# A change to a kernel

A Trainium2 kernel in raw Bass. Each change is traced through the code before it is run; then its result is given, and at the end why.

## The inputs

From the reference program:

~~~python
D_MODEL = 1024
BATCH = 1
SEQ = 256
DEPTH = 2
MEM_LEN = 256
NORM_EPS = 1e-6
SWA_Q_HEADS = 8
SWA_KV_HEADS = 2
SWA_HEAD_DIM = 64
SWA_WINDOW = 128
SWA_BLOCK = 128
ROPE_THETA = 150000.0
MOBA_HEADS = 8
MOBA_HEAD_DIM = 64
MOBA_BLOCK = 256
MOBA_TOPK = 3
MOBA_Q_CHUNK = 64
SSD_D_INNER = D_MODEL
SSD_HEAD_DIM = 64
SSD_HEADS = SSD_D_INNER // SSD_HEAD_DIM
SSD_GROUPS = 2
SSD_D_STATE = 128
SSD_CONV = 4
SSD_CHUNK = 128
DT_MIN = 0.001
DT_MAX = 0.1
X_HEADS = 4
X_HEAD_DIM = D_MODEL // X_HEADS
D_FF = 4 * D_MODEL
N_BRANCH = 3
SWA_Q_W = SWA_Q_HEADS * SWA_HEAD_DIM
SWA_KV_W = SWA_KV_HEADS * SWA_HEAD_DIM
MOBA_W = MOBA_HEADS * MOBA_HEAD_DIM
SSD_BC_W = SSD_GROUPS * SSD_D_STATE
SSD_XBC_W = SSD_D_INNER + 2 * SSD_BC_W
IN_SIZES = (SWA_Q_W, SWA_KV_W, SWA_KV_W, MOBA_W, MOBA_W, MOBA_W, SSD_D_INNER, SSD_XBC_W, SSD_HEADS)
D_IN_PROJ = sum(IN_SIZES)
kernel_name = 'hybrid_swa_moba_ssd_gated_block'
~~~

The reference program's inputs, by name, type and shape:

~~~text
x: float32 [1, 256, 1024]
mem: float32 [1, 256, 1024]
positions: int32 [1, 256]
norm_mix: float32 [2, 1024]
w_in: float32 [2, 1024, 4880]
w_gate: float32 [2, 1024, 3072]
b_gate: float32 [2, 3072]
swa_sinks: float32 [2, 8]
conv_w: float32 [2, 4, 1536]
conv_b: float32 [2, 1536]
dt_bias: float32 [2, 16]
a_log: float32 [2, 16]
d_skip: float32 [2, 16]
ssd_norm: float32 [2, 1024]
w_br_swa: float32 [2, 512, 1024]
w_br_moba: float32 [2, 512, 1024]
w_br_ssd: float32 [2, 1024, 1024]
w_mix_out: float32 [2, 1024, 1024]
norm_cross: float32 [2, 1024]
norm_mem: float32 [2, 1024]
w_cq: float32 [2, 1024, 1024]
w_ckv: float32 [2, 1024, 2048]
w_co: float32 [2, 1024, 1024]
norm_mlp: float32 [2, 1024]
w_up: float32 [2, 1024, 4096]
w_down: float32 [2, 4096, 1024]
final_norm: float32 [1024]
~~~

## The kernel

This version passes the check below. Parts that the changes do not touch are left out, as marked.

~~~python
import math
from contextlib import ExitStack
import numpy as np
import concourse.bass as bass
from concourse import mybir
F32 = mybir.dt.float32
F32R = mybir.dt.float32r
I32 = mybir.dt.int32
ALU = mybir.AluOpType
ACT = mybir.ActivationFunctionType
AX = mybir.AxisListType
P = 128
D = 1024
SEQ = 256
DEPTH = 2
KT = D // P
TT = SEQ // P
EPS = 1e-6
HD = 64
HEADS = 8
SWA_KV = 2
SSD_HEADS = 16
SSD_GROUPS = 2
ROPE_THETA = 150000.0
X_HEADS = 4
D_FF = 4 * D
FF_BLOCKS = D_FF // 512
NEG = -1.0e30
ATT_SCALE = HD ** -0.5
X_SCALE = (D // X_HEADS) ** -0.5
C_QA, C_KVA, C_QB, C_KB, C_VB, C_Z, C_XBC, C_DT = 0, 512, 768, 1280, 1792, 2304, 3328, 4864
PC_NORM = [0, 16, 8, 24]
PC_SSDN, PC_CONVW, PC_CONVB, PC_BGATE, PC_ROWS = 32, 40, 88, 100, 124
PC_DTB, PC_EXPA, PC_DSKIP, PC_SINK, PC_ALL = 124, 140, 156, 172, 180
RING = 3
def make_units():
    units = []
    def unit(kind, orient, weight, row, k_tiles, col, cols, act, index, part=0, first=True, last=True):
        units.append(dict(kind=kind, orient=orient, weight=weight, row=row, kt=k_tiles, col=col, cols=cols,
                          act=act, index=index, first=first, last=last, opens=len(units) - part))
    def stripe_b(kind, weight, col, cols, act, j, k_tiles=(4, 4)):
        for part, kt in enumerate(k_tiles):
            unit(kind, "B", weight, P * sum(k_tiles[:part]), kt, col, cols, act, j, part, part == 0,
                 part == len(k_tiles) - 1)
    def stripes_b(kind, weight, col, act, n):
        for j in range(n):
            stripe_b(kind, weight, col + 512 * j, 512, act, j)
    def stripes_a(kind, weight, col, act, n):
        for j in range(n):
            unit(kind, "A", weight, 0, 8, col + 256 * j, 256, act, j)
    def xbc(j):
        unit("xbc", "A", "w_in", 0, 8, C_XBC + 256 * j, 256, "h", j)
# ... lines 53 to 77 left out
    def up(f):
        for j in range(2):
            unit("up", "A", "w_up", 0, 8, 512 * f + 256 * j, 256, "hf", 2 * f + j)
    def down(f):
        for j in range(2):
            unit("down", "B", "w_down", 512 * f, 4, 512 * j, 512, "relu", 2 * f + j, 0,
                 f == 0, f == FF_BLOCKS - 1)
# ... lines 85 to 90 left out
UNITS = make_units()
NU = len(UNITS)
assert NU % RING == 0
def first_of(kind, index=0):
    return next(u for u, w in enumerate(UNITS) if w["kind"] == kind and w["index"] == index)
U_QA, U_KVA, U_VB = (first_of(k) for k in ("qa", "kva", "vb"))
U_XBC = [first_of("xbc", j) for j in range(6)]
U_Z = [first_of("z", j) for j in range(2)]
U_SWA = U_KVA + 2
U_GATE, U_BRA, U_BRB, U_BRC, U_MIX = (first_of(k) for k in ("gate", "branch_a", "branch_b", "branch_c", "mix"))
U_KX, U_QX, U_VX, U_CO, U_UP = (first_of(k) for k in ("kx", "qx", "vx", "co", "up"))
JOB_SLOT0 = U_SWA + 2
NJOBS = 24
SSD_JOB0, SSD_PAUSE = 16, 2
def job_slot(n):
    return JOB_SLOT0 + n + (SSD_PAUSE if n >= SSD_JOB0 else 0)
def job_at(s):
    return next((n for n in range(NJOBS) if job_slot(n) == s), -1)
SWA_T_SLOT = U_SWA + 1
DT_SLOT = U_VB + 1
ACS_SLOT, BTOK_SLOT, CB_SLOT, STATES_SLOT = U_XBC[3] + 2, U_XBC[4] + 3, U_XBC[5] + 4, U_XBC[5] + 6
XS_SLOTS = (U_Z[1] + 1, U_XBC[5] + 3)
MEM_SQUARE_SLOT, MEM_SCALE_SLOT = U_BRC + 1, U_BRC + 2
NORM_TURN_SLOT = {1: U_MIX, 2: U_QX - 2}
GROUPS = {U_QA: 2, U_CO + 2: 2, NU - 3: 3}
GROUP_ENDS = [u + n - 1 for u, n in GROUPS.items()]
GROUPED = [u + i for u, n in GROUPS.items() for i in range(n)]
CROSS_SLOT0 = U_QX + 1
def job_of(n):
    return n // 8, (n % 8) // 4, n % 4
S_HEAD = SEQ + 4
def head_of(j, i):
    return 2 * j + i
CLOSINGS = [(3, 0, 0, 0), (7, 0, 1, 0), (11, 1, 0, 0), (15, 1, 1, 0),
            (17, 2, 0, 0), (19, 2, 0, 1), (21, 2, 1, 0), (23, 2, 1, 1)]
CLOSE_SLOT = [job_slot(c[0]) + 2 for c in CLOSINGS]
ATTENTION_CLOSINGS, INNER_CLOSINGS, OUTER_CLOSINGS = (0, 1, 2, 3), (6, 7), (4, 5)
TURN_SLOT = [s + (2 if i in INNER_CLOSINGS else 1) for i, s in enumerate(CLOSE_SLOT)]
INNER_SLOTS = (ACS_SLOT, BTOK_SLOT, CB_SLOT) + XS_SLOTS + tuple(TURN_SLOT[i] for i in INNER_CLOSINGS)
assert len(set(INNER_SLOTS)) == len(INNER_SLOTS)
SB_, TB_, OB_, YB_ = 4, 5, 6, 7
def unit_banks(u, w):
    if w["kind"] == "down":
        return [("down", 2 * (w["index"] % 2) + t) for t in range(TT)]
    if w["orient"] == "B":
        return [(w["opens"], t) for t in range(TT)]
    if w["kind"] == "up":
        return [(u, m) for m in range(2)]
    return [(u, i) for i in range(w["cols"] // 256)]
# ... lines 140 to 162 left out
    for i, (_, branch, tile, group) in enumerate(CLOSINGS):
# ... lines 164 to 185 left out
    def use(bank, key):
        where[key] = (bank, uses[bank])
        uses[bank] += 1
# ... lines 189 to 191 left out
        for key in unit_banks(u, w):
# ... lines 193 to 199 left out
        for bank, key in slot_banks(u):
            use(bank, key)
    return where, uses
BANK_OF, BANK_USES = make_banks()
class Signal:
    def __init__(self, sem, per_layer, credit=0):
        self.sem, self.per_layer, self.credit = sem, per_layer, credit
    def at(self, l, n):
        assert n + self.credit > 0
        return self.sem, l * self.per_layer + (n + self.credit)
class Steps:
    def __init__(self, eng, sem):
        self.eng, self.sem, self.n = eng, sem, 0
    def mark(self, ins):
        ins.then_inc(self.sem, 1)
        self.n += 1
    def settle(self):
        self.eng.wait_ge(self.sem, self.n)
    def link(self, ins):
        self.mark(ins)
        self.settle()
def trunk(nc, a, out):
    ctx = ExitStack()
    with ctx:
        top = [-(-nc.sbuf_base // 64) * 64]
        def at(name, shape, dtype, offset):
            return nc.alloc_sbuf_tensor_at(name, shape, dtype, offset=offset)
        def region(n_bytes):
            offset = top[0]
            top[0] += n_bytes
            assert top[0] <= nc.sbuf_usable_end, top[0]
            return offset
        def keep(name, shape, dtype=F32):
            size = int(np.prod(shape[1:])) * 4
            return at(name, shape, dtype, region(-(-size // 32) * 32))
# ... lines 235 to 278 left out
        s_sb = keep("s_sb", [P, 2, 2 * S_HEAD])
        pT_sb = keep("pT_sb", [P, 2, 512])
# ... lines 281 to 292 left out
        mask_ssd = keep("mask_ssd", [P, P])
# ... lines 294 to 300 left out
        pos_f = keep("pos_f", [P, TT])
        angles = pT_sb[:, 0, 0:2 * TT * HD // 2].rearrange("p (s t n) -> p s t n", s=2, t=TT)
        pool_c = keep("pool_c", [P, 7, 2])
        mark_act = keep("mark_act", [P, 2])
        sq = keep("sq", [P, 5, 2])
        ms = keep("ms", [P, 5, 2])
        rstd = keep("rstd", [P, 5, 2])
        neg_max = keep("neg_max", [P, 2, 2 * HEADS])
        row_max = keep("row_max", [P, 2])
        den = keep("den", [P, 2, 2 * HEADS])
        mark_pool = keep("mark_pool", [P, 16])
        mark_sb = keep("mark_sb", [P, 17])
        rden = keep("rden", [P, 2, 2])
        sp = keep("sp", [P, 6, TT * SSD_HEADS])
        dt_sb = keep("dt_sb", [P, TT, SSD_HEADS])
        a_dt = keep("a_dt", [P, TT, SSD_HEADS])
        acs = keep("acs", [P, TT, SSD_HEADS])
        decay = keep("decay", [P, 2, SSD_HEADS])
        ssq = keep("ssq", [P, 1])
        sms = keep("sms", [P, 1])
        srstd = keep("srstd", [P, 1])
        sq_last = keep("sq_last", [P, TT, 2])
        xmax = keep("xmax", [P, 2])
        xden = keep("xden", [P, 2])
        psum = ctx.enter_context(nc.psum_tensor("psum", [P, 8, 512], F32))
        def sem(name):
            return ctx.enter_context(nc.semaphore(name))
        loads = [2 if w["kind"] == "kva" else 1 for w in UNITS]
        raw_loaded = [Signal(sem(f"raw_loaded{i}"), 16 * sum(loads[i::RING])) for i in range(RING)]
        mem_loaded = Signal(sem("mem_loaded"), 16)
# ... lines 331 to 345 left out
        masked = Signal(sem("masked"), 16, 1)
        exp_done = Signal(sem("exp_done"), NJOBS)
        weighed = Signal(sem("weighed"), 8)
        values_done = Signal(sem("values_done"), NJOBS)
        rden_made, probs_scaled = Signal(sem("rden_made"), SSD_JOB0), Signal(sem("probs_scaled"), SSD_JOB0)
        conv_done = Signal(sem("conv_done"), 6)
        conv_tanh = Signal(sem("conv_tanh"), 6)
        xbc_ready = Signal(sem("xbc_ready"), 6)
        z_tanh = Signal(sem("z_tanh"), 4)
        sp_arg = Signal(sem("sp_arg"), 1)
        sp_exp = Signal(sem("sp_exp"), 1)
        adt_ready = Signal(sem("adt_ready"), 1)
        acs_turned = Signal(sem("acs_turned"), 1)
        acs_stored = Signal(sem("acs_stored"), 16)
        acs_spread = Signal(sem("acs_spread"), 16 * 8)
        decays_made = Signal(sem("decays_made"), 8)
        decay_arg = Signal(sem("decay_arg"), 1)
        decay_exp = Signal(sem("decay_exp"), 1)
        xdec_ready = Signal(sem("xdec_ready"), 1)
        ssd_y = Signal(sem("ssd_y"), 4)
        ssd_sq = Signal(sem("ssd_sq"), 4)
        ssd_rstd = Signal(sem("ssd_rstd"), 4, 1)
        ssd_yn = Signal(sem("ssd_yn"), 4, 1)
        close_hi = Signal(sem("close_hi"), 8)
        mg_ready = Signal(sem("mg_ready"), 4)
        mg_hi = Signal(sem("mg_hi"), 4)
        mg_lo = Signal(sem("mg_lo"), 4)
# ... lines 373 to 394 left out
        def norm_place(l, n, b):
            return 4 * n + ((0, 2, 1, 3)[b] if (l, n) == (0, 0) else b) + 1
        def bank(key):
            return psum[:, BANK_OF[key][0], :]
        def is_free(l, key):
            b, k = BANK_OF[key]
            return bank_free[b], l * BANK_USES[b] + (k + 1)
        def is_full(l, key):
            b, k = BANK_OF[key]
            return bank_full[b], l * FULLS[b] + (FULL_OF[key] + 1)
        def is_read(l, key):
            b, k = BANK_OF[key]
            return bank_free[b], l * BANK_USES[b] + (k + 2)
        def wait_lo(eng, l, u):
            if u % NU == 0:
                eng.wait_ge(*lo_first.at(l, 2))
            else:
                eng.wait_ge(*lo_ready.at(l, u))
        def x_left(eng, l, t):
            if l == 0:
                eng.wait_ge(x_loaded[t], 16)
                return
            for j in range(2):
                b, k = BANK_OF[("down", 2 * j + t)]
                assert k == BANK_USES[b] - 1
                eng.wait_ge(bank_free[b], l * BANK_USES[b] + 1)
        def wait_read(eng, l, keys):
            last = {}
            for key in keys:
                b, k = BANK_OF[key]
                if b not in last or k > BANK_OF[last[b]][1]:
                    last[b] = key
            for key in last.values():
                eng.wait_ge(*is_read(l, key))
        def free(key):
            return bank_free[BANK_OF[key][0]]
        def full(key):
            return bank_full[BANK_OF[key][0]]
        FULL_OF, FULLS = {}, [0] * 8
        for key, (b, k) in sorted(BANK_OF.items(), key=lambda kv: (kv[1][0], kv[1][1])):
# ... lines 435 to 440 left out
        acs_rows = nc.dram_tensor("acs_rows", (DEPTH, TT, SSD_HEADS * P), F32, kind="Internal").ap()
# ... lines 442 to 445 left out
        def prev_user(u):
            return u - RING
        def unit_bank(u, i):
            return unit_banks(u, UNITS[u])[i]
        def wide(ap, n):
            return ap.unsqueeze(2).to_broadcast([P, ap.shape[1], n])
        @block.sync
        def _(sp):
            for l in range(DEPTH):
                for u, w in enumerate(UNITS):
                    if u == U_BRC + 3:
                        sp.wait_ge(*ssd_y.at(l, 4))
                        sp.dma_start(mem_sb[:], a["mem"].rearrange("b (t p) d -> p (b t) d", p=P))\
                          .then_inc(mem_loaded.sem, 16)
                    if u == ACS_SLOT + RING + 1:
                        sp.wait_ge(*acs_turned.at(l, 1))
                        sp.dma_start(acs_rows[l].rearrange("t (h p) -> h t p", p=P),
                                     acsT[:].rearrange("h (t p) -> h t p", p=P)).then_inc(acs_stored.sem, 16)
                    n = job_at(u - RING + 1)
                    if n >= SSD_JOB0:
                        if n == SSD_JOB0:
                            sp.wait_ge(*acs_stored.at(l, 16))
                        if n < SSD_JOB0 + 2:
                            sp.wait_ge(*values_done.at(l, n - 1))
                        else:
                            sp.wait_ge(*decays_made.at(l, n - 1 - SSD_JOB0))
                        _, t, j = job_of(n)
                        sp.dma_start(pT_sb[:, n % 2, :], acs_rows[l, t, 4 * j * P:4 * (j + 1) * P]
                                     .partition_broadcast(P)).then_inc(acs_spread.sem, 16)
                    if l == 0 and u == RING:
                        for name, r0, n in (("norm_cross", 8, 8), ("norm_mem", 16, 8), ("norm_mlp", 24, 8),
                                            ("ssd_norm", PC_SSDN, 8), ("conv_b", PC_CONVB, 12),
                                            ("b_gate", PC_BGATE, 24)):
                            sp.dma_start(rows[r0:r0 + n, :, :], a[name].rearrange("l (k p) -> k l p", p=P))\
                              .then_inc(par_loaded, 16)
                        sp.dma_start(rows[PC_CONVW:PC_CONVB, :, :],
                                     a["conv_w"].rearrange("l t (c p) -> (t c) l p", p=P)).then_inc(par_loaded, 16)
                        for name, c0, n in (("dt_bias", PC_DTB, SSD_HEADS), ("a_log", PC_EXPA, SSD_HEADS),
                                            ("d_skip", PC_DSKIP, SSD_HEADS), ("swa_sinks", PC_SINK, HEADS)):
                            sp.dma_start(cols[:, :, c0:c0 + n], a[name].partition_broadcast(P))\
                              .then_inc(heads_loaded, 16)
                    n = w["kt"] * w["cols"]
                    if u >= RING:
                        wait_lo(sp, l, prev_user(u))
                    else:
                        sp.wait_ge(*lo_ready.at(l, prev_user(u) + 1))
                    dst = raw[:, u % RING, 0:n].rearrange("p (k n) -> p k n", n=w["cols"])
                    src = weights[w["weight"]][l, w["row"]:w["row"] + w["kt"] * P, :]
                    src = src.rearrange("(k p) n -> p k n", p=P)
                    n = w["cols"]
                    if (l, u) == (0, 0):
                        for t in range(TT):
                            sp.dma_start(x_sb[:, t, :], a["x"][0, t * P:(t + 1) * P, :]).then_inc(x_loaded[t], 16)
                    if l == 0 and u < 2:
                        sp.dma_start(dst[:, 0:2, :], src[:, 0:2, w["col"]:w["col"] + n])\
# ... lines 501 to 508 left out
                    sp.dma_start(dst[:, :, 0:n], src[:, :, w["col"]:w["col"] + n])\
                      .then_inc(raw_loaded[u % RING].sem, 16)
            sp.wait_ge(*unit_done.at(DEPTH - 1, U_CO))
            sp.dma_start(gain[:], a["final_norm"].partition_broadcast(P)).then_inc(gain_loaded, 16)
            for t in range(TT):
                sp.wait_ge(fin_ready, t + 1)
                sp.dma_start(out[0, t * P:(t + 1) * P, 0:512], h_tok[:, t, 0:512]).then_inc(stored, 16)
            sp.wait_ge(stored, 16 * 2 * TT)
        @block.gpsimd
        def _(pool):
            POOL_CONSTANTS = (1.0 / D, SSD_GROUPS / D, EPS, -0.5, X_SCALE ** -2 / D, X_SCALE ** -2 * EPS, -1.0)
            NORM_CONSTANTS = ((1.0 / D, EPS, 3), (1.0 / D, EPS, 3), (X_SCALE ** -2 / D, X_SCALE ** -2 * EPS, 3),
# ... lines 521 to 536 left out
            def select(ap, step, base, channel, op, fill):
                pool.affine_select(out=ap, in_=ap, pattern=[[step, P]], compare_op=op, fill=fill, base=base,
                                   channel_multiplier=channel).then_inc(const_made, 1)
# ... lines 540 to 544 left out
            def step(sem, value, ins):
                ins.then_inc(sem, 1)
                pool.wait_ge(sem, value)
            def norm(n, t0, t1, mean_made, made):
                mean, eps, power = NORM_CONSTANTS[n]
                ts = slice(t0, t1)
                step(*mean_made, pool.tensor_scalar(ms[:, n, ts], sq[:, n, ts], mean, eps, ALU.mult, ALU.add))
                pool.tensor_tensor(rstd[:, n, ts], ms[:, n, ts], pool_c[:, power, ts], ALU.pow).then_inc(made, 1)
            def weigh(l, n):
                _, c, q = job_of(n)
                if n == SSD_JOB0:
                    pool.wait_ge(*is_read(l, ("cb",)))
                pool.wait_ge(*exp_done.at(l, n + 1))
                i = SSD_GROUPS * c + q // 2
                s = s_sb[:, n % 2, 0:512].rearrange("p (h k) -> p h k", k=P)
                pool.tensor_tensor(s, s, cbT[:, i:i + 1, :].to_broadcast([P, 4, P]), ALU.mult)\
                    .then_inc(weighed.sem, 1)
            for l in range(DEPTH):
# ... lines 563 to 565 left out
                pool.wait_ge(*decay_exp.at(l, 1))
                pool.wait_ge(*acs_stored.at(l, 16))
                pool.wait_ge(*is_read(l, ("xs", 1, 0)))
                pool.tensor_tensor(xdec[:].rearrange("p (h d) -> p h d", d=HD),
# ... lines 570 to 588 left out
        NCONST = 16
        NPAR = 16 * 7
        @block.scalar
        def _(act):
            act.dma_start(rows[0:KT, :, :], a["norm_mix"].rearrange("l (k p) -> k l p", p=P)).then_inc(mix_loaded, 16)
            act.dma_start(pos_i[:], a["positions"].rearrange("b (t p) -> p (b t)", p=P),
                          allow_slow_non_contiguous=True).then_inc(pos_loaded, 16)
            act.dma_start(inv_f[:], inv.ap()[0].partition_broadcast(P)).then_inc(pos_loaded, 16)
            act.wait_ge(lo_ready.sem, RING)
            act.activation(mark_act[:], pool_c[:, 0, :], ACT.Square)
            def hi(l, u):
                w, slot = UNITS[u], u % RING
                n = w["kt"] * w["cols"]
                act.wait_ge(*raw_loaded[slot].at(l, 16 * sum(loads[slot:u + 1:RING])))
                act.wait_ge(*unit_done.at(l, prev_user(u) + 1))
                act.activation(w_hi[:, slot, 0:n], raw[:, slot, 0:n], ACT.Copy).then_inc(hi_ready.sem, 1)
            def hi_half(l, u, part):
                cs = slice(1024 * part, 1024 * (part + 1))
                act.wait_ge(*unit_done.at(l, prev_user(u) + 1))
                if l == 0 and part == 0:
                    act.wait_ge((raw_first, raw_second)[u], 16)
                else:
                    act.wait_ge(*raw_loaded[u].at(l, 16))
                act.activation(w_hi[:, u, cs], raw[:, u, cs], ACT.Copy)\
                   .then_inc(hi_ready.sem if part else (hi_first, hi_second)[u].sem, 1)
            def square(n, t, src, done):
                waste = xdec[:, 512 * t:512 * (t + 1)] if n in (1, 3) else tmp[:, t, :]
                act.activation(waste.bitcast(mybir.dt.bfloat16), src[:, t, :], ACT.Square,
                               accum_out=sq[:, n, t:t + 1]).then_inc(done, 1)
            def norm_gain_hi(l, n, banks=range(4)):
# ... lines 619 to 623 left out
                for b in banks:
# ... lines 625 to 637 left out
                    ins.then_inc(norm_hi.sem, 1)
            def out_of_bank(l, key, dst, src=None):
                src = bank(key) if src is None else src
                act.activation(dst, src, ACT.Copy).then_inc(free(key), 1)
            def two(ap):
                return ap.rearrange("p (k n) -> p k n", n=SEQ)
# ... lines 644 to 692 left out
            def relu_high(l, j):
                act.wait_ge(*relu_sq.at(l, j + 1))
                act.activation(relu_hi[:, (j // 2) % 2, 2 * (j % 2):2 * (j % 2) + 2, :], two(pT_sb[:, j % 2, :]),
                               ACT.Copy).then_inc(relu_h.sem, 1)
            def merged_hi(l, j):
                act.wait_ge(*mg_ready.at(l, j + 1))
                act.activation(act_hi[:, 2 * j:2 * j + 2, :], mg_sb[:, 2 * j:2 * j + 2, :], ACT.Copy, scale=0.5)\
                   .then_inc(mg_hi.sem, 1)
            def turned_probs(l, n):
                if not 0 <= n < 16:
                    return
                n_cols = 2 * (job_of(n)[1] + 1) * P
                act.wait_ge(*is_full(l, ("probsT", n)))
                if n >= 2:
                    act.wait_ge(*values_done.at(l, n - 1))
                out_of_bank(l, ("probsT", n), pT_sb[:, n % 2, 0:n_cols], bank(("probsT", n))[:, 0:n_cols])
            def exps(l, n):
                if not 0 <= n < NJOBS:
                    return
                branch, t, j = job_of(n)
                if branch == 2:
                    act.wait_ge(*decays_made.at(l, n - SSD_JOB0 + 1))
                    act.activation(s_sb[:, n % 2, 0:512], s_sb[:, n % 2, 0:512], ACT.Exp).then_inc(exp_done.sem, 1)
                    return
                act.wait_ge(*masked.at(l, n + 1))
                columns = (t + 1) * P + (branch == 0)
                for i in range(2):
                    h = HEADS * t + head_of(j, i)
                    s = s_sb[:, n % 2, i * S_HEAD:i * S_HEAD + columns]
                    ins = act.activation(s, s, ACT.Exp, bias=neg_max[:, branch, h:h + 1], scale=ATT_SCALE,
                                         accum_out=den[:, branch, h:h + 1])
                ins.then_inc(exp_done.sem, 1)
            def scale_probs(l, n):
                if not 0 <= n < SSD_JOB0:
                    return
                keys = (job_of(n)[1] + 1) * P
                act.wait_ge(*rden_made.at(l, n + 1))
                for i in range(2):
                    s = s_sb[:, n % 2, i * S_HEAD:i * S_HEAD + keys]
                    ins = act.activation(s, s, ACT.Copy, scale=rden[:, n % 2, i:i + 1])
                ins.then_inc(probs_scaled.sem, 1)
            def close_hi_part(l, i):
                _, branch, t, g = CLOSINGS[i]
                if branch < 2:
                    src = bank(("values", CLOSINGS[i][0] - 3))
                    act.wait_ge(*values_done.at(l, CLOSINGS[i][0] + 1))
                    dst = (ya_hi, yb_hi)[branch]
                    act.activation(dst[:, :, t * P:(t + 1) * P], src.rearrange("p (k n) -> p k n", n=P), ACT.Copy)\
# ... lines 741 to 744 left out
                if i == 4:
                    act.wait_ge(*values_done.at(l, 16))
                for k in range(4):
                    c = PC_SSDN + 4 * g + k
# ... lines 749 to 751 left out
            def cross_exps(l, h):
                act.wait_ge(*xmax_ready.at(l, h + 1))
                if h >= 2:
                    act.wait_ge(*is_full(l, ("xprobsT", h - 2)))
                act.wait_ge(*xprobs.at(l, h))
                for t in range(TT):
                    ins = act.activation(s_sb[:, h % 2, t * SEQ:(t + 1) * SEQ],
                                         bank(("xscore", h))[:, t * SEQ:(t + 1) * SEQ], ACT.Exp,
                                         bias=xmax[:, t:t + 1], scale=rstd[:, 2, t:t + 1],
                                         accum_out=xden[:, t:t + 1])
                ins.then_inc(free(("xscore", h)), 1)
            def cross_out_hi(l, h):
                act.wait_ge(*is_full(l, ("xvalues", h)))
                act.activation(o_hi[:, 2 * h:2 * h + 2, :], two(bank(("xvalues", h))), ACT.Copy)\
                   .then_inc(xo_hi.sem, 1)
# ... lines 767 to 792 left out
            def sines():
                act.wait_ge(angle_ready, 1)
                act.activation(cos2[:, :, 0:32], angles[:, 0], ACT.Sin).then_inc(sines_ready, 1)
                act.activation(sin2[:, :, 32:64], angles[:, 1], ACT.Sin).then_inc(sines_ready, 1)
                act.wait_ge(cols_turned, 2)
                act.wait_ge(cols_ready, 1)
                act.activation(half[:], cols[:, :, 0:PC_ROWS], ACT.Copy, scale=0.5).then_inc(half_ready, 1)
                act.wait_ge(half_ready, 1)
                act.wait_ge(heads_loaded, 16 * 4)
            start(0)
            for l in range(DEPTH):
                for u, w in enumerate(UNITS):
# ... lines 805 to 822 left out
                    if u == ACS_SLOT:
                        act.wait_ge(*decay_arg.at(l, 1))
                        act.activation(decay[:], decay[:], ACT.Exp).then_inc(decay_exp.sem, 1)
                    turned_probs(l, job_at(u - 1))
                    if u == STATES_SLOT:
# ... lines 828 to 843 left out
                    if w["kind"] == "z" and w["last"]:
                        exps(l, job_at(u))
                    if w["kind"] == "branch_c":
                        merged_hi(l, w["index"])
                    if u + RING < NU and w["kind"] != "xbc":
                        hi(l, u + RING)
                    if (l, u) == (0, U_QA + 1):
                        sines()
                    if w["kind"] == "up":
                        relu_high(l, w["index"])
                    if u == U_SWA:
                        act.wait_ge(*sp_arg.at(l, 1))
                        act.activation(sp[:, 1, :], sp[:, 0, :], ACT.Exp, scale=-1.0).then_inc(sp_exp.sem, 1)
                        act.activation(expa[:], cols[:, l, PC_EXPA:PC_DSKIP], ACT.Exp)\
                           .then_inc(a_exp.sem, 1)
                    if w["kind"] != "xbc" and not (w["kind"] == "z" and w["last"]):
                        exps(l, job_at(u))
                    if 0 <= h < X_HEADS:
                        cross_exps(l, h)
                    for hh in (0, 1) if u == U_VX + 2 else ():
                        cross_out_hi(l, hh)
                    if u == MEM_SQUARE_SLOT:
                        act.wait_ge(*mem_loaded.at(l, 16))
                        act.wait_ge(*ssd_sq.at(l, 4))
                        for t in range(TT):
                            square(1, t, mem_sb, sq_done.sem)
                    for n in (1, 2):
                        if u == NORM_TURN_SLOT[n]:
                            norm_gain_hi(l, n)
                    if u == NORM_TURN_SLOT[2] or u == U_UP + 4:
# ... lines 874 to 892 left out
        def _(pe):
# ... lines 894 to 898 left out
            def rows_turn():
                pe.wait_ge(par_loaded, NPAR)
                pe.wait_ge(mix_cols, 1)
                for l in range(DEPTH):
                    pe.transpose(psum[:, 2 + l, 0:PC_ROWS], rows[0:PC_ROWS, l, :], ident[0:PC_ROWS, 0:PC_ROWS])\
                      .then_inc(rows_turned, 1)
# ... lines 905 to 1001 left out
                def products(x, w, ks, first=False, last=False):
                    for k in ks:
                        ins = pe.matmul(dst, x[:, 4 * u + k, ts], w[:, k, :], start=first and u == 0 and k == 0,
                                        stop=last and u == 1 and k == ks[-1])
                    return ins
# ... lines 1007 to 1031 left out
            def norm0_turn(l, t, halves=range(2)):
                pe.wait_ge(*htok_done.at(l, t + 1))
                for half in halves:
                    key = ("norm", 0, 2 * t + half)
                    pe.wait_ge(*is_free(l, key))
                    for i in range(4):
                        k = 4 * half + i
                        ins = pe.transpose(bank(key)[:, i * P:(i + 1) * P], h_tok[:, t, k * P:(k + 1) * P], ident[:])
                    ins.then_inc(full(key), 1)
# ... lines 1041 to 1057 left out
            def inner(l, u):
                if u == ACS_SLOT:
                    pe.wait_ge(const_made, NCONST)
                    pe.wait_ge(*adt_ready.at(l, 1))
                    pe.wait_ge(*is_free(l, ("acs",)))
                    dst = bank(("acs",))
                    pe.matmul(dst[:, 0:2 * SSD_HEADS], tri[:], a_dt[:].rearrange("p t h -> p (t h)"),
# ... lines 1065 to 1067 left out
                    for t in range(TT):
                        ins = pe.matmul(dst[0:SSD_HEADS, (t + 1) * P:(t + 2) * P], a_dt[:, t, :], tri[:],
                                        start=True, stop=True)
                    ins.then_inc(full(("acs",)), 1)
                if u == CB_SLOT:
                    pe.wait_ge(*xbc_ready.at(l, 6))
# ... lines 1074 to 1101 left out
            def swa_turn(l):
                pe.wait_ge(*roped.at(l, 4))
                for i in range(3):
                    key = ("qkT", i)
                    pe.wait_ge(*is_free(l, key))
                    for kk in range(2):
                        for t in range(TT):
                            k = 2 * i + kk
                            ins = pe.transpose(bank(key)[:, kk * SEQ + t * P:kk * SEQ + (t + 1) * P],
                                               qk_tok[:, t, k * P:(k + 1) * P], ident[:])
                    ins.then_inc(full(key), 1)
# ... lines 1113 to 1127 left out
            def job_turn(l, n):
                branch, t, j = job_of(n)
                key = ("probsT", n)
                pe.wait_ge(*probs_scaled.at(l, n + 1))
                pe.wait_ge(*is_free(l, key))
                for i in range(2):
                    for k in range(t + 1):
                        c, c0 = (i * (t + 1) + k) * P, i * S_HEAD + k * P
                        ins = pe.transpose(bank(key)[:, c:c + P], s_sb[:, n % 2, c0:c0 + P], ident[:])
                ins.then_inc(full(key), 1)
            def job_values(l, n):
# ... lines 1139 to 1155 left out
                else:
                    for k in range(t + 1):
                        for i in range(2):
# ... lines 1159 to 1161 left out
                            ins = pe.matmul(bank(key)[i * HD:(i + 1) * HD, j * P:(j + 1) * P], v,
                                            pT_sb[:, n % 2, c:c + P], start=k == 0, stop=k == t)
                ins.then_inc(values_done.sem, 1)
            def close_turn(l, i):
                key = ("closeT", i)
                pe.wait_ge(*ssd_yn.at(l, i - 3))
                pe.wait_ge(*is_free(l, key))
                for k in range(4):
                    ins = pe.transpose(bank(key)[:, k * P:(k + 1) * P], y_tok[:, k * P:(k + 1) * P], ident[:])
                ins.then_inc(full(key), 1)
            def cross_scores(l, h):
                key = ("xscore", h)
                wait_read(pe, l, ([(U_KX + i, 0) for i in range(4)] if h == 0 else []) + [(U_QX + h, 0)])
                pe.wait_ge(*is_free(l, key))
                for t in range(TT):
                    for kk in range(2):
                        ins = pe.matmul(bank(key)[:, t * SEQ:(t + 1) * SEQ], q_xT[:, 2 * h + kk, t * P:(t + 1) * P],
                                        k_xT[:, 2 * h + kk, :], start=kk == 0, stop=kk == 1)
                ins.then_inc(full(key), 1)
            def cross_turn(l, h):
                key = ("xprobsT", h)
                pe.wait_ge(*xprobs.at(l, h + 1))
                pe.wait_ge(*is_free(l, key))
                for t in range(TT):
                    for m in range(2):
                        ins = pe.transpose(bank(key)[:, m * SEQ + t * P:m * SEQ + (t + 1) * P],
                                           s_sb[:, h % 2, t * SEQ + m * P:t * SEQ + (m + 1) * P], ident[:])
                ins.then_inc(full(key), 1)
            def cross_values(l, h):
                key = ("xvalues", h)
                for t in range(TT):
                    pe.wait_ge(*is_read(l, unit_bank(U_VX + 1 + 2 * (h // 2), t)))
                pe.wait_ge(*is_read(l, ("xprobsT", h)))
                pe.wait_ge(*is_free(l, key))
                for dd in range(2):
                    for m in range(2):
                        c = h * SEQ + dd * P
                        ins = pe.matmul(bank(key)[:, dd * SEQ:(dd + 1) * SEQ], v_x[:, m, c:c + P], pT_x[:, h, m, :],
                                        start=m == 0, stop=m == 1)
                ins.then_inc(full(key), 1)
# ... lines 1202 to 1261 left out
        def _(dve):
            steps = Steps(dve, dve_steps)
            TWO_PI = 2.0 * math.pi
            PI_PARTS = (6.28125, 0.0019350051879882812, TWO_PI - 6.28125 - 0.0019350051879882812)
            ROUND = 1.5 * 2.0 ** 23
# ... lines 1267 to 1290 left out
            def lo(l, u):
                slot, n = u % RING, UNITS[u]["kt"] * UNITS[u]["cols"]
                dve.wait_ge(*hi_ready.at(l, u + 1))
                dve.tensor_tensor(w_lo[:, slot, 0:n], raw[:, slot, 0:n], w_hi[:, slot, 0:n].bitcast(F32),
                                  ALU.subtract).then_inc(lo_ready.sem, 1)
            def two(ap):
                return ap.rearrange("p (k n) -> p k n", n=SEQ)
            def mem_scale(l):
                dve.wait_ge(*rstd_done.at(l, 3))
                for t in range(TT):
                    dve.tensor_scalar(mem_sb[:, t, :], mem_sb[:, t, :], rstd[:, 1, t:t + 1], None, ALU.mult)\
                       .then_inc(mem_scaled.sem, 1)
# ... lines 1303 to 1323 left out
            def rope(l, key, src, n_heads, t, dst, copies):
# ... lines 1325 to 1341 left out
                steps.mark(dve.tensor_tensor(dst[:, :, 0, :], a0, a1, ALU.add))
                dve.tensor_tensor(dst[:, :, 1, :], a0, a1, ALU.add).then_inc(roped.sem, 1)
            def softplus_dt(l):
                shape = [P, TT, SSD_HEADS]
# ... lines 1346 to 1393 left out
            def add_to_x(key, t, j):
                xs = x_sb[:, t, 512 * j:512 * j + 512]
                dve.tensor_tensor(xs, xs, bank(key), ALU.add).then_inc(free(key), 1)
            def down_out(l, t, j):
                if (t, j) == (0, 0):
                    dve.wait_ge(*rstd_done.at(l, 5))
                    dve.wait_ge(*tile0_done.at(l, 3))
                if t == 1:
                    dve.wait_ge(*unit_done.at(l, NU - 1 + j))
                key, xs = ("down", 2 * j + t), x_sb[:, t, 512 * j:512 * j + 512]
                dve.scalar_tensor_tensor(xs, bank(key), rstd[:, 3, t:t + 1], xs, ALU.mult, ALU.add)\
                   .then_inc(free(key), 1)
            def start(l):
                def scaled(t):
                    dve.wait_ge(*rstd_done.at(l, t + 1))
                    dve.tensor_scalar(h_tok[:, t, :], x_sb[:, t, :], rstd[:, 0, t:t + 1], None, ALU.mult)\
                       .then_inc(htok_done.sem, 1)
                def lo_half(u, part):
                    cs = slice(1024 * part, 1024 * (part + 1))
                    if part:
                        dve.wait_ge(*hi_ready.at(l, u + 1))
                    else:
                        dve.wait_ge(*(hi_first, hi_second)[u].at(l, 1))
                    made = lo_first if u == 0 else (lo_second, lo_ready)[part]
                    dve.tensor_tensor(w_lo[:, u, cs], raw[:, u, cs], w_hi[:, u, cs].bitcast(F32), ALU.subtract)\
                       .then_inc(made.sem, 1)
# ... lines 1420 to 1448 left out
            def parameters():
                dve.wait_ge(rows_turned, DEPTH)
                dve.tensor_copy(cols[:, 0, KT:PC_ROWS], psum[:, 2, KT:PC_ROWS]).then_inc(cols_turned, 1)
                dve.tensor_copy(cols[:, 1, 0:PC_ROWS], psum[:, 3, 0:PC_ROWS]).then_inc(cols_turned, 1)
                sine_angles()
                dve.wait_ge(heads_loaded, 16 * 4)
                dve.tensor_scalar(cols[:, :, PC_SINK:PC_ALL], cols[:, :, PC_SINK:PC_ALL], 1.0 / ATT_SCALE, None,
                                  ALU.mult).then_inc(cols_ready, 1)
            def sine_tables():
                dve.wait_ge(cols_turned, 2)
                dve.wait_ge(cols_ready, 1)
                dve.wait_ge(const_made, NCONST)
                dve.wait_ge(sines_ready, 2)
                steps.mark(dve.tensor_copy(cos2[:, :, 32:64], cos2[:, :, 0:32]))
                steps.mark(dve.tensor_scalar(sin2[:, :, 0:32], sin2[:, :, 32:64], -1.0, None, ALU.mult))
                steps.settle()
                dve.wait_ge(half_ready, 1)
            def out_gain(t, j):
                key, cs = ("down", 2 * j + t), slice(512 * j, 512 * (j + 1))
                dve.wait_ge(gain_ready, 1)
                b, _ = BANK_OF[key]
                dve.wait_ge(bank_free[b], DEPTH * BANK_USES[b] + 1)
                dve.tensor_tensor(h_tok[:, t, cs], x_sb[:, t, cs], gain[:, cs], ALU.mult).then_inc(gained, 1)
            def out_lower(t):
                dve.wait_ge(rstd_fin, t + 1)
                dve.wait_ge(gained, 2 * t + 1)
                dve.tensor_scalar(h_tok[:, t, 0:512], h_tok[:, t, 0:512], rstd[:, 4, t:t + 1], None, ALU.mult)\
                   .then_inc(fin_ready, 1)
            def evacuate(l, u):
# ... lines 1478 to 1519 left out
                elif kind == "z":
                    for t in range(TT):
                        key = unit_bank(u, t)
                        dve.wait_ge(*z_tanh.at(l, 2 * j + t + 1))
                        dve.scalar_tensor_tensor(z_sb[:, t, 512 * j:512 * j + 512], tmp[:, t, :], 1.0, bank(key),
                                                 ALU.add, ALU.mult).then_inc(free(key), 1)
                elif kind in ("branch_a", "branch_b", "branch_c"):
                    for i, key in enumerate(unit_banks(u, w)):
# ... lines 1528 to 1550 left out
                elif kind == "up":
                    dve.wait_ge(*up_lo.at(l, j + 1))
                    for m in range(2):
                        key, s = (u, m), tmp[:, j % 2, m * SEQ:(m + 1) * SEQ]
                        dve.tensor_tensor(s, s, bank(key)[:, 0:SEQ], ALU.add).then_inc(free(key), 1)
                    for m in range(2):
                        dve.wait_ge(*is_read(l, (u, m)))
# ... lines 1558 to 1560 left out
            def merged_lo(l, j):
                dve.wait_ge(*mg_hi.at(l, j + 1))
                cs = slice(2 * j, 2 * j + 2)
                dve.scalar_tensor_tensor(act_lo[:, cs, :], mg_sb[:, cs, :], 0.5, act_hi[:, cs, :].bitcast(F32),
                                         ALU.mult, ALU.subtract).then_inc(mg_lo.sem, 1)
            def relu_low(l, j):
                dve.wait_ge(*relu_h.at(l, j + 1))
                f, m = (j // 2) % 2, slice(2 * (j % 2), 2 * (j % 2) + 2)
                dve.tensor_tensor(relu_lo[:, f, m, :], two(pT_sb[:, j % 2, :]), relu_hi[:, f, m, :].bitcast(F32),
                                  ALU.subtract).then_inc(relu_l.sem, 1)
            def job_mask(l, n):
                branch, t, j = job_of(n)
                if n < SSD_JOB0:
                    for i in range(2):
                        dve.wait_ge(*is_full(l, ("score", n, i)))
                else:
                    dve.wait_ge(*acs_spread.at(l, 16 * (n - SSD_JOB0 + 1)))
                if 2 <= n < 18:
                    dve.wait_ge(*is_full(l, ("probsT", n - 2)))
                elif n >= 18:
                    dve.wait_ge(*values_done.at(l, n - 1))
                if branch == 2:
                    if n == 16:
                        dve.wait_ge(*decay_arg.at(l, 1))
                    for i in range(4):
                        h = 4 * j + i
                        ins = dve.scalar_tensor_tensor(s_sb[:, n % 2, i * P:(i + 1) * P],
                                                       pT_sb[:, n % 2, i * P:(i + 1) * P],
                                                       acs[:, t, h:h + 1], mask_ssd[:], ALU.subtract, ALU.min)
                    ins.then_inc(decays_made.sem, 1)
                    return
                dve.wait_ge(*masked.at(l, n))
                dve.memset(mark_sb[:, 1 + n:2 + n], 0.0)
                keys = (t + 1) * P
                mask = (mask_swa, mask_moba)[branch][:, 2 * P - keys:2 * P]
                if branch == 0:
                    c = PC_SINK + head_of(j, 0)
                    sinks = s_sb[:, n % 2, :].rearrange("p (i k) -> p i k", k=S_HEAD)[:, :, keys:keys + 1]
                    steps.mark(dve.tensor_copy(sinks, cols[:, l, c:c + 2].unsqueeze(2)))
                for i in range(2):
                    c, key = i * S_HEAD, ("score", n, i)
                    dve.tensor_tensor_reduce(s_sb[:, n % 2, c:c + keys], bank(key)[:, 0:keys], mask, 1.0,
                                             -3.0e38, ALU.add, ALU.max, row_max[:, i:i + 1]).then_inc(free(key), 1)
                for i in range(2):
                    dve.wait_ge(*is_read(l, ("score", n, i)))
# ... lines 1606 to 1611 left out
            def recips(l, n):
                if not 0 <= n < SSD_JOB0:
                    return
                branch, t, j = job_of(n)
                h = HEADS * t + head_of(j, 0)
                dve.wait_ge(*exp_done.at(l, n + 1))
                dve.reciprocal(rden[:, n % 2, :], den[:, branch, h:h + 2]).then_inc(rden_made.sem, 1)
            def close(l, i):
                job, branch, t, g = CLOSINGS[i]
                before = xd_sb[:, g, t, :] if branch == 2 else None
                if branch == 2 and t == 1:
# ... lines 1623 to 1629 left out
                    steps.link(dve.tensor_tensor(before, before, xd_sb[:, g, t, :], ALU.add))
                dve.wait_ge(*values_done.at(l, job + 1))
                if i > 4:
                    dve.wait_ge(*is_full(l, ("closeT", i - 1)))
                key = ("values", job - 1)
                dve.tensor_tensor(y_tok[:], bank(key), before, ALU.add).then_inc(free(key), 1)
                dve.wait_ge(*is_read(l, key))
                dve.scalar_tensor_tensor(y_tok[:], y_tok[:], 0.5, z_sb[:, t, 512 * g:512 * (g + 1)],
# ... lines 1638 to 1643 left out
                dve.wait_ge(*ssd_rstd.at(l, i - 3))
                dve.tensor_scalar(y_tok[:], y_tok[:], srstd[:], None, ALU.mult).then_inc(ssd_yn.sem, 1)
            def close_lo_part(l, i):
                job, branch, t, g = CLOSINGS[i]
# ... lines 1648 to 1650 left out
                if branch < 2:
                    d_hi, d_lo = ((ya_hi, ya_lo), (yb_hi, yb_lo))[branch]
                    dve.tensor_tensor(d_lo[:, :, ts], bank(key).rearrange("p (k n) -> p k n", n=P),
                                      d_hi[:, :, ts].bitcast(F32), ALU.subtract).then_inc(free(key), 1)
                    return
                for k in range(4):
                    c = PC_SSDN + 4 * g + k
                    ins = dve.scalar_tensor_tensor(yc_lo[:, 4 * g + k, ts], bank(key)[:, k * P:(k + 1) * P],
                                                   cols[:, l, c:c + 1], yc_hi[:, 4 * g + k, ts].bitcast(F32),
                                                   ALU.mult, ALU.subtract)
                ins.then_inc(free(key), 1)
            def cross_out_lo(l, h):
                dve.wait_ge(*xo_hi.at(l, h + 1))
                cs = slice(2 * h, 2 * h + 2)
                dve.tensor_tensor(o_lo[:, cs, :], two(bank(("xvalues", h))), o_hi[:, cs, :].bitcast(F32),
                                  ALU.subtract).then_inc(free(("xvalues", h)), 1)
            def sums_of_adt(l):
                key = ("acs",)
                n = SSD_HEADS
                dve.wait_ge(*is_full(l, key))
                dve.tensor_copy(acsT[:], bank(key)[0:SSD_HEADS, P:P + SEQ]).then_inc(acs_turned.sem, 1)
                steps.link(dve.tensor_copy(acs[:].rearrange("p t h -> p (t h)"), bank(key)[:, 0:2 * n]))
                dve.tensor_tensor(decay[:, 0, :], bank(key)[:, 2 * n:3 * n], acs[:, 0, :], ALU.subtract)\
                   .then_inc(free(key), 1)
                dve.tensor_copy(decay[:, 1, :], acs[:, 1, :]).then_inc(decay_arg.sem, 1)
            def xs_tokens(l, g):
                if g == 0:
                    dve.wait_ge(*values_done.at(l, 8))
                for t in range(TT):
                    dve.wait_ge(*is_full(l, ("xs", g, t)))
                for t in ((1, 0), (0, 1))[g]:
                    key = ("xs", g, t)
                    src = bank(key).rearrange("p (h d) -> p h d", d=HD)
                    hs = slice(8 * g, 8 * g + 8)
                    steps.mark(dve.tensor_tensor(xdt[:, t, 512 * g:512 * (g + 1)].rearrange("p (h d) -> p h d", d=HD),
# ... lines 1686 to 1757 left out
            dve.wait_ge(gain_loaded, 16)
            dve.tensor_scalar(gain[:], gain[:], float(D) ** 0.5, None, ALU.mult).then_inc(gain_ready, 1)
            for t in range(TT):
                for j in range(2):
# ... lines 1762 to 1764 left out
_INS = ["x", "mem", "positions", "norm_mix", "w_in", "w_gate", "b_gate", "swa_sinks", "conv_w", "conv_b", "dt_bias",
        "a_log", "d_skip", "ssd_norm", "w_br_swa", "w_br_moba", "w_br_ssd", "w_mix_out", "norm_cross", "norm_mem",
        "w_cq", "w_ckv", "w_co", "norm_mlp", "w_up", "w_down", "final_norm"]
def kernel(**inputs):
# ... lines 1769 to 1772 left out
    for name in _INS:
        arr = np.ascontiguousarray(inputs[name])
        arrays[f"in_{name}_dram"] = arr
        args[name] = nc.dram_tensor(f"in_{name}_dram", arr.shape, mybir.dt.from_np(arr.dtype),
                                    kind="ExternalInput").ap()
    out = nc.dram_tensor("out_0_dram", (1, SEQ, D), F32, kind="ExternalOutput").ap()
# ... lines 1779 to 1782 left out
~~~

## The check

Each version is built for the chip and then run in the instruction-level simulator with its race detector on. The run must end, and the outputs must be finite and agree with the reference within bounds. A version can fail by a data race, a semaphore race, a deadlock, NaN or inf, wrong values, a read of memory that it has not written, or a refusal by the build. The simulator fills memory that was never written with NaN and refuses most reads of bytes that still belong to an earlier tile. The race detector takes semaphore waits and drains, with what follows from them, as order. Queue order serves between TensorE's matmuls and transposes, except in the row-tile case below; on another engine it does not order a compute instruction's write after an earlier compute instruction's read, whatever the distance. It also counts as data races, when nothing orders them, two engines on one PSUM bank and 32-partition quadrant, reads included; two matmuls from different row tiles of one tiling mode into one bank and quadrant; and two Pool instructions in which different Q7 cores both read or both write the same 16 partitions, the cores being counted from each operand's start partition. A wait on an engine's compute instruction covers its earlier compute instructions. Most reads of SBUF or PSUM bytes last written under another tensor's name are refused, padding included.

## Change 1, to the kernel above

~~~diff
--- before.py
+++ after.py
@@ -315,6 +315,7 @@
         dt_sb = keep("dt_sb", [P, TT, SSD_HEADS])
         a_dt = keep("a_dt", [P, TT, SSD_HEADS])
         acs = keep("acs", [P, TT, SSD_HEADS])
+        neg_acs = keep("neg_acs", [P, TT, SSD_HEADS])
         decay = keep("decay", [P, 2, SSD_HEADS])
         ssq = keep("ssq", [P, 1])
         sms = keep("sms", [P, 1])
@@ -461,17 +462,6 @@
                         sp.wait_ge(*acs_turned.at(l, 1))
                         sp.dma_start(acs_rows[l].rearrange("t (h p) -> h t p", p=P),
                                      acsT[:].rearrange("h (t p) -> h t p", p=P)).then_inc(acs_stored.sem, 16)
-                    n = job_at(u - RING + 1)
-                    if n >= SSD_JOB0:
-                        if n == SSD_JOB0:
-                            sp.wait_ge(*acs_stored.at(l, 16))
-                        if n < SSD_JOB0 + 2:
-                            sp.wait_ge(*values_done.at(l, n - 1))
-                        else:
-                            sp.wait_ge(*decays_made.at(l, n - 1 - SSD_JOB0))
-                        _, t, j = job_of(n)
-                        sp.dma_start(pT_sb[:, n % 2, :], acs_rows[l, t, 4 * j * P:4 * (j + 1) * P]
-                                     .partition_broadcast(P)).then_inc(acs_spread.sem, 16)
                     if l == 0 and u == RING:
                         for name, r0, n in (("norm_cross", 8, 8), ("norm_mem", 16, 8), ("norm_mlp", 24, 8),
                                             ("ssd_norm", PC_SSDN, 8), ("conv_b", PC_CONVB, 12),
@@ -706,13 +696,22 @@
                 if n >= 2:
                     act.wait_ge(*values_done.at(l, n - 1))
                 out_of_bank(l, ("probsT", n), pT_sb[:, n % 2, 0:n_cols], bank(("probsT", n))[:, 0:n_cols])
+            def spread(l, n):
+                _, t, j = job_of(n)
+                act.dma_start(pT_sb[:, n % 2, :], acs_rows[l, t, 4 * j * P:4 * (j + 1) * P].partition_broadcast(P))\
+                   .then_inc(acs_spread.sem, 16)
             def exps(l, n):
                 if not 0 <= n < NJOBS:
                     return
                 branch, t, j = job_of(n)
                 if branch == 2:
                     act.wait_ge(*decays_made.at(l, n - SSD_JOB0 + 1))
-                    act.activation(s_sb[:, n % 2, 0:512], s_sb[:, n % 2, 0:512], ACT.Exp).then_inc(exp_done.sem, 1)
+                    if n + 2 < NJOBS:
+                        spread(l, n + 2)
+                    for i in range(4):
+                        h, s = 4 * j + i, s_sb[:, n % 2, i * P:(i + 1) * P]
+                        ins = act.activation(s, s, ACT.Exp, bias=neg_acs[:, t, h:h + 1])
+                    ins.then_inc(exp_done.sem, 1)
                     return
                 act.wait_ge(*masked.at(l, n + 1))
                 columns = (t + 1) * P + (branch == 0)
@@ -858,6 +857,11 @@
                            .then_inc(a_exp.sem, 1)
                     if w["kind"] != "xbc" and not (w["kind"] == "z" and w["last"]):
                         exps(l, job_at(u))
+                    if u == job_slot(SSD_JOB0) - 1:
+                        act.wait_ge(*acs_stored.at(l, 16))
+                        for n in (SSD_JOB0, SSD_JOB0 + 1):
+                            act.wait_ge(*values_done.at(l, n - 1))
+                            spread(l, n)
                     if 0 <= h < X_HEADS:
                         cross_exps(l, h)
                     for hh in (0, 1) if u == U_VX + 2 else ():
@@ -1580,14 +1584,10 @@
                 elif n >= 18:
                     dve.wait_ge(*values_done.at(l, n - 1))
                 if branch == 2:
-                    if n == 16:
-                        dve.wait_ge(*decay_arg.at(l, 1))
-                    for i in range(4):
-                        h = 4 * j + i
-                        ins = dve.scalar_tensor_tensor(s_sb[:, n % 2, i * P:(i + 1) * P],
-                                                       pT_sb[:, n % 2, i * P:(i + 1) * P],
-                                                       acs[:, t, h:h + 1], mask_ssd[:], ALU.subtract, ALU.min)
-                    ins.then_inc(decays_made.sem, 1)
+                    dve.tensor_tensor(s_sb[:, n % 2, 0:512].rearrange("p (h k) -> p h k", k=P),
+                                      pT_sb[:, n % 2, :].rearrange("p (h k) -> p h k", k=P),
+                                      mask_ssd[:].unsqueeze(1).to_broadcast([P, 4, P]), ALU.add)\
+                       .then_inc(decays_made.sem, 1)
                     return
                 dve.wait_ge(*masked.at(l, n))
                 dve.memset(mark_sb[:, 1 + n:2 + n], 0.0)
@@ -1670,6 +1670,8 @@
                 dve.wait_ge(*is_full(l, key))
                 dve.tensor_copy(acsT[:], bank(key)[0:SSD_HEADS, P:P + SEQ]).then_inc(acs_turned.sem, 1)
                 steps.link(dve.tensor_copy(acs[:].rearrange("p t h -> p (t h)"), bank(key)[:, 0:2 * n]))
+                steps.link(dve.tensor_scalar(neg_acs[:].rearrange("p t h -> p (t h)"), bank(key)[:, 0:2 * n], -1.0,
+                                             None, ALU.mult))
                 dve.tensor_tensor(decay[:, 0, :], bank(key)[:, 2 * n:3 * n], acs[:, 0, :], ALU.subtract)\
                    .then_inc(free(key), 1)
                 dve.tensor_copy(decay[:, 1, :], acs[:, 1, :]).then_inc(decay_arg.sem, 1)
~~~

### Trace

1. The diff, hunk by hunk.
- Hunk 1: new SBUF tensor `neg_acs` [P, 2, 16] fp32, 128 bytes per partition, placed before `decay`.
- Hunk 2: SP loses the broadcast DMAs `acs_rows` → `pT_sb[:, n % 2, :]`, with their waits on `acs_stored`, `values_done`, `decays_made` and the increment of `acs_spread`.
- Hunk 3: ACT gains `spread(l, n)`, the same DMA. `exps` for branch 2 issues `spread(l, n + 2)` and splits one Exp into four with `bias=neg_acs[:, t, h:h + 1]`; `exp_done` rises on the last.
- Hunk 4: at `u == job_slot(16) - 1`, ACT waits on `acs_stored`, then on `values_done` and `spread` for n = 16, 17.
- Hunk 5: DVE `job_mask` drops the `decay_arg` wait; four `subtract`/`min` ops become one `tensor_tensor` add of `mask_ssd`.
- Hunk 6: DVE writes `neg_acs` = −1 × `bank(("acs",))[:, 0:32]`.

2. Space and legality. `top[0]` grows by 128 bytes; the total cannot be formed from the printed lines. ACT already issues DMAs at its start, and an fp32 to fp32 copy needs no cast. The new `tensor_tensor` has two SBUF inputs starting at partition 0; the new `tensor_scalar` has one PSUM input and an fp32 SBUF output. The bias is a [128, 1] SBUF operand like `neg_max`. Each operand is legal.

3. Indices. `job_of(n)` = (n // 8, (n % 8) // 4, n % 4). n = 16: t = 0, j = 0, heads 0–3. n = 19: t = 0, j = 3, heads 12–15, source columns 1536:2048 of 2048. n = 23: t = 1, j = 3. All fall within `neg_acs` and `acs_rows`. Counts per layer: `decays_made` 8 (one per job), `exp_done` one per job, `acs_spread` 2 + 6 DMAs = 128 = `16 * 8`. The constants agree.

4. Is `neg_acs` written before ACT reads it? DVE writes it in `sums_of_adt` under `steps.link`, which waits for completion. ACT waits at ACS_SLOT on `decay_arg`, raised by a later DVE instruction, and again on `decays_made`. Across layers, the layer 1 write follows DVE's layer 0 wait `values_done.at(0, 24)` in `close` (job 23). That stands behind `weighed` and `exp_done` only through `job_values`, whose waits are left out. The PSUM read precedes the instruction that raises `free(key)`. The dropped `decay_arg` wait guarded the DVE read of `acs`, which this op no longer makes.

5. Removed SP waits, and their effect on DMA overlap. With J = JOB_SLOT0, `job_slot(14)` = J+14, `job_slot(15)` = J+15, `job_slot(16)` = J+18, `job_slot(17)` = J+19. The old SP code issued job n's DMA at u = job_slot(n) + 2, so job 16 at J+20 and job 17 at J+21. Between them stood `wait_lo(sp, l, prev_user(u))` and a weight load. That wait is for the DVE `lo` of unit u − 3; its place relative to `job_mask(16)` in the DVE loop is left out. So the old order between the two DMAs cannot be stated.

6. The new issue point, run by hand for l = 0 at u = J+17 on ACT:
- `act.wait_ge(*acs_stored.at(l, 16))`: 16.
- n = 16: wait `values_done` ≥ 15, DMA into `pT_sb[:, 0, :]`, `acs_spread` += 16.
- n = 17: wait `values_done` ≥ 16, DMA into `pT_sb[:, 1, :]`, `acs_spread` += 16.

Buffer reuse: job 14's values (count 15) are the last PE read of half 0, job 15's (count 16) of half 1. ACT's own writes there, `turned_probs(14)` and `(15)`, come at u = J+15 and J+16, before J+17, and PE's reads follow them. The overwrite is covered, and ACT has produced what those waits need, so no cycle shows here.

7. Can the wait on `acs_spread` be met by different increments? DVE in `job_mask(16)` waits `acs_spread.at(l, 16 * (n - SSD_JOB0 + 1))` = 16 in layer 0, then reads `pT_sb[:, 0, :]`. Between the two `spread` calls ACT waits only on `values_done` ≥ 16, a PE semaphore. Does that count follow completion of DMA 16? Count 16 is job 15's values, which the PE runs from `probsT` 15; `job_mask(16)` feeds `decays_made`, `exp_done` 17, `weighed` and job 16's values. No printed line ties count 16 to DMA 16. Both DMAs are therefore in flight on one semaphore. The Trainium skill, "DMA: Bandwidth & Descriptors", states that each of up to 16 engines posts its own +1, that completion is not FIFO per issuing engine, and that with two DMAs sharing a semaphore the later one's completions can fill the count before the first has landed. The value 16 can be reached by DMA 16, by DMA 17 or by a mix. The wait at 16 is ambiguous, and the read of `pT_sb[:, 0, :]` behind it is not ordered after its DMA.

8. Middle trips. `exps(16)` waits `decays_made` ≥ 1, then issues DMA 18 into half 0: DVE's read of half 0 is done, which matches the removed SP wait (n − 1 − 16 = 1 for n = 18). But `decays_made` ≥ 1 implies only `acs_spread` ≥ 16; DMA 17 may still run when DMA 18 starts, so the wait for 32 in `job_mask(17)` can be filled by DMA 18. The pattern repeats through DMA 23, issued in `exps(21)` after `decays_made` ≥ 6. Only the wait for 128 in job 23 is unambiguous. The old code used the same `decays_made` bound, but had `wait_lo` in addition and issued later; the new code has no such extra wait.

9. Deadlock. SP stores `acs_rows` at u = ACS_SLOT + 4, after loads that need `hi`/`lo` of earlier units; ACT waits for it at J+17. The relation of ACS_SLOT to J lies in `make_units`, left out, so a cycle is neither shown nor excluded.

10. Values. The old op computed min(row − acs, mask); the new path computes exp((row + mask) − acs). These agree if `mask_ssd` is 0 where kept and very negative elsewhere, and row − acs ≤ 0 where kept. With `min`, kept entries could equally hold 0 or a large positive bound; the construction of `mask_ssd` is left out. With 0 and `NEG`, masked entries give exp(−1e30) = 0, and kept ones match up to rounding at the clamp. Nothing printed yields a NaN.

11. Neighbours on ACT. The four Exps touch disjoint column blocks of `s_sb`, written by DVE before `decays_made`; the increment on the last covers the earlier three for Pool's `weigh`.

12. Weighing. The fault in step 7 lies in printed lines and does not depend on timing for detection: two increments of 16 on `acs_spread`, unordered against the wait for 16. It is met at `job_mask(0, 16)`, before the read of `pT_sb[:, 0, :]` that could be reported as a data race, and before the repeats of step 8. The deadlock of step 9 and the mask question of step 10 rest on lines left out. The version is expected to fail with a semaphore race on `acs_spread`.

Verdict before the run: it fails with a semaphore race (chance of passing: 14 in 100).

### Result

The version failed with a semaphore race.

~~~text
SemaphoreRace: DVE (I-11103) waits for semaphore $148 acs_spread >= 16, which can be met by Activation (I-1055) (incremented it to 16) and also by Activation (I-1057) (incremented it to 32): on hardware the wait may pass after either.
~~~

## Trying a fix

Step 7 finds this: DVE's I-11103 is the layer 0 wait for 16 on `acs_spread`; Activation's I-1055 and I-1057 are likely DMAs 16 and 17. Step 8 shows the repeats. Each half of `pT_sb` needs its own semaphore, since `decays_made` already orders its reuse.

~~~diff
--- before.py
+++ after.py
@@ -359,5 +359,5 @@
         acs_turned = Signal(sem("acs_turned"), 1)
         acs_stored = Signal(sem("acs_stored"), 16)
-        acs_spread = Signal(sem("acs_spread"), 16 * 8)
+        acs_spread = [Signal(sem(f"acs_spread{i}"), 16 * 4) for i in range(2)]
         decays_made = Signal(sem("decays_made"), 8)
         decay_arg = Signal(sem("decay_arg"), 1)
@@ -700,5 +700,5 @@
                 _, t, j = job_of(n)
                 act.dma_start(pT_sb[:, n % 2, :], acs_rows[l, t, 4 * j * P:4 * (j + 1) * P].partition_broadcast(P))\
-                   .then_inc(acs_spread.sem, 16)
+                   .then_inc(acs_spread[n % 2].sem, 16)
             def exps(l, n):
                 if not 0 <= n < NJOBS:
@@ -1579,5 +1579,5 @@
                         dve.wait_ge(*is_full(l, ("score", n, i)))
                 else:
-                    dve.wait_ge(*acs_spread.at(l, 16 * (n - SSD_JOB0 + 1)))
+                    dve.wait_ge(*acs_spread[n % 2].at(l, 16 * ((n - SSD_JOB0) // 2 + 1)))
                 if 2 <= n < 18:
                     dve.wait_ge(*is_full(l, ("probsT", n - 2)))
~~~

Each semaphore gets four DMAs, 64 per layer. DMA n + 2 is issued only after `decays_made` shows that DVE passed the wait for DMA n on the same semaphore, so no uncounted increment can meet it. One more semaphore is taken, likely within the 256 on the core, of which some are reserved. The remaining risks are a left-out use of `acs_spread`, the slot order of the new ACT waits, and kept entries of `mask_ssd` that are not 0; these seem less likely than a pass. Chance of passing: 84 in 100.

The patched version passed the check.

The pass confirms the cause and the patch in the simulator; the patched version was not run on a chip. The patch cures the fault: each `spread` onto a semaphore is issued after DVE's wait for the previous one there. It adds no wait and gives up no part of the change, at the price of one more semaphore. Splitting the semaphore also mends the repeats of step 8, and the pass shows that the forecast's three doubts do not hold in the simulator.

## Why change 1 failed

The message gives the rule that decides the case: a wait that either of two increments can meet is refused. An increment that the wait does not count is safe if it is ordered after the wait, or after the increments that the wait counts. Before the change, SP issued the two DMAs one unit apart, with `wait_lo`, a weight load and the wait for `values_done` ≥ 16 between them. That version passed, but the lines that would show what gave the order are left out.

A chip is exposed too (not run): the Trainium skill, "DMA: Bandwidth & Descriptors", states that a later DMA's engine completions can fill a shared count while the first destination is still stale.

The trace in hindsight. Step 7 decided it, and it holds. The patched version differs only in the `acs_spread` lines, so its pass settles, in the simulator, the doubts that rested on left-out lines: the cross-layer order of `neg_acs` in step 4, the deadlock of step 9 and the `mask_ssd` arithmetic of step 10, within the check's bounds. It settles nothing about the chip. Step 5's question, whether `wait_lo` ordered the old DMAs, stays unproven from the printed lines. Step 8's claim that the old code issued later does not follow either: SP's `u` runs ahead of ACT's, since SP's load of unit u feeds the `hi` that ACT runs in slot u − 3. The message names only the wait for 16, not the repeats of step 8.

To carry over. When DMA issue moves to another engine or an earlier slot, check for each wait on the DMA semaphore whether an increment it does not count can meet it; one that is ordered after the wait, or after the increments it counts, is safe. Two buffers that are filled concurrently and awaited one at a time, with no such order, can be given one semaphore each.
